# A change to a kernel

A Trainium2 kernel in raw Bass. Each change is traced through the code before it is run; then its result is given, and at the end why.

## The inputs

From the reference program:

~~~python
D_MODEL = 2048
BATCH = 1
SEQ = 512
DEPTH = 1
DEC_BATCH = 8
DEC_SEQ = 1
PAST_LEN = 1024
PAGE_SIZE = 128
HEAD_DIM = 128
MIX_WIDTH = D_MODEL
W_DIFF = MIX_WIDTH // 2
DK_DIFF = HEAD_DIM
DV_DIFF = 2 * HEAD_DIM
H_DIFF = W_DIFF // DV_DIFF
W_DIL = MIX_WIDTH // 4
H_DIL = W_DIL // HEAD_DIM
DILATIONS = ((128, 1), (512, 4), (2048, 16))
MAX_WINDOW = 2048
W_MEM = MIX_WIDTH // 4
H_MEM = W_MEM // HEAD_DIM
N_MEM = 256
IN_WIDTH = 4 * W_DIFF + 4 * W_DIL + 2 * W_MEM
Q_BLOCK = 128
EPS = 1e-6
NEG_INF = -1e30
kernel_name = 'hymba_diff_dilated_mem_decoder_step'
_drawn_inputs = setup_inputs
def setup_inputs(seed: int = 0) -> dict:
    key = jax.random.key(seed)
    ks = jax.random.split(key, 24)
    f = jnp.float32
    n_pages = PAST_LEN // PAGE_SIZE
    n_used = DEC_BATCH * n_pages
    n_pool = n_used + n_used // 4
    win_buf = min(MAX_WINDOW, PAST_LEN)
    nrm = jax.random.normal
    return {
        'x_prompt': nrm(ks[0], (BATCH, SEQ, D_MODEL), f),
        'x_sample': nrm(ks[1], (DEC_BATCH, DEC_SEQ, D_MODEL), f),
        'mem_prompt': nrm(ks[2], (BATCH, N_MEM, D_MODEL), f),
        'cache_k_diff': nrm(ks[3], (DEPTH, n_pool, PAGE_SIZE, H_DIFF, 2, DK_DIFF), f),
        'cache_v_diff': nrm(ks[4], (DEPTH, n_pool, PAGE_SIZE, H_DIFF, DV_DIFF), f),
        'page_table': jax.random.permutation(ks[5], n_pool)[:n_used].reshape(DEC_BATCH, n_pages).astype(jnp.int32),
        'cache_k_win': nrm(ks[6], (DEPTH, DEC_BATCH, win_buf, H_DIL, HEAD_DIM), f),
        'cache_v_win': nrm(ks[7], (DEPTH, DEC_BATCH, win_buf, H_DIL, HEAD_DIM), f),
        'cache_mem_k': nrm(ks[8], (DEPTH, DEC_BATCH, N_MEM, H_MEM, HEAD_DIM), f),
        'cache_mem_v': nrm(ks[9], (DEPTH, DEC_BATCH, N_MEM, H_MEM, HEAD_DIM), f),
        'g_norm': 1.0 + 0.02 * nrm(ks[10], (DEPTH, D_MODEL), f),
        'w_in': nrm(ks[11], (DEPTH, D_MODEL, IN_WIDTH), f) * D_MODEL ** -0.5,
        'lambda_q1': 0.1 * nrm(ks[12], (DEPTH, DK_DIFF), f),
        'lambda_k1': 0.1 * nrm(ks[13], (DEPTH, DK_DIFF), f),
        'lambda_q2': 0.1 * nrm(ks[14], (DEPTH, DK_DIFF), f),
        'lambda_k2': 0.1 * nrm(ks[15], (DEPTH, DK_DIFF), f),
        'g_subln': 1.0 + 0.02 * nrm(ks[16], (DEPTH, DV_DIFF), f),
        'g_mem_norm': 1.0 + 0.02 * nrm(ks[17], (DEPTH, D_MODEL), f),
        'w_mem_kv': nrm(ks[18], (DEPTH, D_MODEL, 2 * W_MEM), f) * D_MODEL ** -0.5,
        'w_out': nrm(ks[19], (DEPTH, MIX_WIDTH, D_MODEL), f) * MIX_WIDTH ** -0.5,
        'g_final': 1.0 + 0.02 * nrm(ks[20], (D_MODEL,), f),
    }
def setup_inputs(seed=0):
    import zlib
    import numpy as np
    out = dict(_drawn_inputs(seed))
    spreads = {}
    factors = {'g_norm': 2.81, 'g_subln': 8.0, 'g_mem_norm': 2.825, 'g_final': 2.868}
    for name, (base, spread) in spreads.items():
        noise = np.random.default_rng([zlib.crc32(name.encode()), seed]).standard_normal(out[name].shape)
        drawn = base * np.exp(spread * noise) if base else spread * noise
        out[name] = __import__('jax').numpy.asarray(drawn.astype(out[name].dtype))
    for name, factor in factors.items():
        out[name] = (out[name] * factor).astype(out[name].dtype)
    return out
~~~

## The kernel

This version passes the check below. Parts that the changes do not touch are left out, as marked.

~~~python
import math
from contextlib import ExitStack
import numpy as np
import concourse.bass as bass
from concourse import mybir
F32 = mybir.dt.float32
F32R = mybir.dt.float32r
I32 = mybir.dt.int32
ALU = mybir.AluOpType
ACT = mybir.ActivationFunctionType
AX_X = mybir.AxisListType.X
P = 128
D_MODEL = 2048
KT = D_MODEL // P
SEQ = 512
NBLK = SEQ // P
DB = 8
TOK = SEQ + DB
HALF = TOK // 2
CUT = 264
WIDE = TOK - CUT
# ... lines 22 to 30 left out
WIN_RING = 8
# ... lines 32 to 36 left out
PAGE_RING = 6
# ... lines 38 to 79 left out
TILES = tiles()
AT = {t: n for n, t in enumerate(TILES)}
# ... lines 82 to 87 left out
def units():
    out, n = [], 0
    while n < N_TILES:
        kind, e, c = TILES[n]
# ... lines 92 to 95 left out
UNITS_OF_TILES = units()
OPS, START, DONE, PAIRS_OF_TILES = [], [], {}, []
for _u, _tiles in enumerate(UNITS_OF_TILES):
    START.append(len(OPS))
    _n_ops = 4 if len(_tiles) == 1 else 2 * len(PRODUCTS)
    OPS += [(_u, _o) for _o in range(_n_ops)]
    DONE[_tiles[0]] = START[_u] + (4 if len(_tiles) == 1 else 12)
    if len(_tiles) == 2:
        DONE[_tiles[1]] = START[_u] + 14
        PAIRS_OF_TILES.append(_u)
# ... lines 106 to 112 stand in the diff
IN_END = START[UNIT_OF[FIRST_OUT]]
FIRST_KEPT = START[UNIT_OF[AT["y", KT - TWICE, 1]]]
FIRST_AGAIN = START[UNIT_OF[AT["y", KT - TWICE, 2]]]
N_SPLITS = FIRST_AGAIN
SUMS_AT = (("S1", 0, -1), ("S1", 1, 0), ("S2", 0, 1), ("S2", 1, 2), ("S3", 0, 4), ("S3", 1, 5), ("S4", 0, 6), ("S4", 1, 7))
PARTS_AT = (("c1", 2), ("C11", 4), ("U", 8), ("X", 8), ("V", 10), ("C22", 10), ("C12", 12), ("C21", 14))
SUM_TURN = {(name, i): j for j, (name, i, _) in enumerate(SUMS_AT)}
SPLIT_AT = {(k, a, i): START[u] + 2 * p + i for u, k in PAIR_AT.items() for p, (a, _) in enumerate(PRODUCTS) for i in range(2)}
SUM_SLOT = {"S1": 0, "S3": 0, "S2": 2, "S4": 2}
RAW_ORDER = (("A11", 0), ("A11", 1), ("A21", 0), ("A22", 0), ("A12", 0), ("A21", 1), ("A22", 1), ("A12", 1))
def raw_loads():
    loads, of_op, of_raw = [], {}, {}
    free = [(-10 + j, j, None) for j in range(WIN_RING)]
    used = [0] * WIN_RING
    for u, tiles in enumerate(UNITS_OF_TILES):
# ... lines 128 to 132 left out
        for what, i in sources:
            free.sort()
            at, slot, event = free.pop(0)
# ... lines 136 to 153 left out
        for p, (a, _) in enumerate(PRODUCTS):
# ... lines 155 to 158 left out
LOADS, LOAD_OF_OP, LOAD_OF_RAW = raw_loads()
SQUARES = ((2, 9), (3, 12), (4, 14), (5, 18))
def cat_slot(kind, h, c):
    return {"qd": 2 * h + c, "qw": 2 * H + h, "qm": 3 * H + h, "gm": 3 * H + h}[kind]
# ... lines 163 to 181 left out
STEPS = att_steps()
GROUPS = (0, 1, 3, 2)
G_TILES = (PAGES, PAGES, 2, 2)
WINDOW, MEMORY = 2, 3
# ... lines 186 to 196 left out
    if UNIT_OF[n] not in PAIR_AT:
# ... lines 198 to 207 left out
def plan():
# ... lines 209 to 212 left out
    def put(s, kind, what=None, cost=0.0, pe=0.0):
        slots[s].append((kind, what))
        load[s] += cost
        span[s] += pe
    for i, s in SQUARES:
        put(s, "squares", i)
        put(s + 1, "scale", i)
    for u in range(N_PREP):
        put(16 + 3 * u // 2, "prep", (1, u), 0.7)
    put(2, "mem", "squares")
    put(7, "mem", "rstd")
    put(11, "consts")
    put(20, "lambda")
    for k, s in enumerate((6, 7, 11, 25)):
        put(s, "xs", k, 0.2)
    for u in range(N_PREP):
        put(29 + u // 2, "prep", (2, u), 0.7)
# ... lines 230 to 238 stand in the diff
            put(Y_NAT_AT(n), "ynat", n, 0.8)
            put(Y_NAT_AT(n) + (2 if c == 0 else 0), "ysq", n)
            if (h, c) == (KT - 1, 1):
                put(s + 2, "mean", 0)
                for k in range(2 * (NBLK - HEAD)):
                    put(s + 3 + 2 * k // (4 - HEAD), "norm", (HEAD + k // 2, k % 2))
                for k, later in enumerate((2, 3, 6, 8)):
                    put(s + later, "ys", k)
    for u, k in PAIR_AT.items():
        for j, (_, _, turn) in enumerate(SUMS_AT):
            put(START[u] + turn, "sum", (k, j))
        for part, turn in PARTS_AT:
            put(START[u] + turn, "part", (k, part))
    put(DONE[AT["qd", 1, 1]] + 1, "qrows", 0)
    put(DONE[AT["qd", 3, 1]] + 1, "qrows", 1)
    put(DONE[AT["qm", 3, 0]] + 2, "qrows", 2)
# ... lines 255 to 257 left out
    for t, (kind, h, i, s) in enumerate(STEPS):
# ... lines 259 to 290 left out
    for kind, what in order:
# ... lines 292 to 301 left out
        else:
# ... lines 303 to 306 left out
            least = DONE[queries[g]] + 4 if kind == "dk" else soft_end[g] + 1
            if kind == "dv":
# ... lines 309 to 312 left out
            while s < least:
                passed += room[s]
                s += 1
            assert s < end, (kind, what, s)
            slots[s].append((kind, what))
            keys_end[g] = s
# ... lines 319 to 331 stand in the diff
    for jobs in slots:
        row = []
        turns = any(kind in ("B", "D", "nat", "qrows", "kvrows") or (kind, what) == ("soft", 1) for kind, what in jobs)
        free = ["tb", "ob"] if turns else ["ob", "tb"]
        waits = any(kind == "C" and STEPS[what][0] == "diff" for kind, what in jobs)
        rank["dk"] = rank["dv"] = 3.5 if waits else 8
        for kind, what in sorted(jobs, key=lambda j: rank.get(j[0], 6)):
            banks = bank.get(kind, "")
            if kind == "mem":
                banks = {"squares": "", "rstd": "ob"}[what]
            if kind == "xs":
                banks = ("tb", "", "ob", "")[what]
            if kind == "ys":
                banks = ("", "ob", "", "tb")[what]
            if kind == "soft":
                banks = ("", "tb", "ob", "ob", "")[what[1]]
# ... lines 348 to 359 left out
PLAN = plan()
USE = {(kind, what): use for jobs in PLAN for kind, what, use in jobs}
SLOT = {(kind, what): s for s, jobs in enumerate(PLAN) for kind, what, _ in jobs}
LAST_STEP = {}
for _t, (_kind, _h, _i, _s) in enumerate(STEPS):
    LAST_STEP[_kind, _h] = _t
NAT_K = [n for n, t in enumerate(TILES) if t[0] in ("mk", "kd", "kw")]
NAT_V = [n for n, t in enumerate(TILES) if t[0] in ("mv", "vd", "vw")]
ORDER_OF = {0: 0, 2: 1, 3: 2, 4: 3, 5: 4}
KEPT_KINDS = ("qd", "qw", "qm", "kd", "kw", "vd", "vw", "gd", "gw")
KEPT = {}
# ... lines 371 to 376 stand in the diff
for _t, _step in enumerate(STEPS):
    if _step[0] != "diff":
        RECS[_t] = len(RECS)
    SCORES_READ[_t] = sum(x[0] != "mem" for x in STEPS[:_t + 1])
Z_FREED, _freed = {}, [0, 0]
for _u, _tiles in enumerate(UNITS_OF_TILES):
# ... lines 383 to 385 left out
assert all(Z_FREED[UNIT_OF[_n]] == _n // 2 + 1 for _n in range(FIRST_OUT))
# ... lines 387 to 391 left out
for _u, _tiles in enumerate(UNITS_OF_TILES):
# ... lines 393 to 409 left out
Q_ROWS = ((0, 4, 0), (4, 4, 1), (12, 4, 0), (8, 4, 1))
# ... lines 411 to 414 left out
for _i, (_, _value, (_g, _b, _tile)) in enumerate(UNITS):
    _before = LANDED[_i - PAGE_RING] if _i >= PAGE_RING else 0
    LANDED.append(_before + (32 if (_g, _tile) == (WINDOW, 1) else 16))
def hybrid_decoder(nc, x_prompt, x_sample, mem_prompt, cache_k_diff, cache_v_diff, page_table, cache_k_win,
# ... lines 419 to 422 left out
    with ExitStack() as ctx:
        def sb(name, shape, dt=F32):
            return ctx.enter_context(nc.sbuf_tensor(name, shape, dt))
        def sem(name):
            return ctx.enter_context(nc.semaphore(name))
# ... lines 428 to 439 left out
        gate = shared("gate", [P, 4 * TOK])
        gate_t = gate[:, :].rearrange("p (k t) -> p k t", k=4)
# ... lines 442 to 479 left out
        cat_t = cat[:, :].rearrange("p (k t) -> p k t", k=KT)
        nat = cat[:, 0:NBLK * D_MODEL].rearrange("p (t f) -> p t f", t=NBLK)
        k_nat = sb("k_nat", [P, 3 * HALF])
        part = k_nat[:, :].rearrange("p (i t) -> p i t", i=3)
        tall = sb("tall", [P, 2, TOK])
# ... lines 485 to 532 left out
        s_raw = [sem(f"weights_loaded{i}") for i in range(WIN_RING)]
        s_hi = sem("weights_hi")
        s_lo = sem("weights_lo")
        s_sum = sem("weights_summed")
        s_quarter = sem("quarter_multiplied")
        s_pact, s_pdve = sem("part_copied"), sem("parts_added")
        s_tadd, s_tsum, s_thi, s_tlo = sem("t_operands_set"), sem("t_chain"), sem("t_operands_hi"), sem("t_operands_lo")
# ... lines 540 to 545 stand in the diff
        s_ofull, s_ofree = sem("out_full"), sem("out_free")
        s_max, s_exp, s_rec, s_probs = sem("row_max"), sem("probs_exp"), sem("probs_rec"), sem("probs_ready")
        s_osq, s_orstd = sem("o_squares"), sem("o_rstd")
        s_kout, s_vout = sem("k_stored"), [sem("v_stored0"), sem("v_stored1")]
        s_mvout = sem("mv_stored")
        s_keep = sem("sample_columns_kept")
        s_lam = sem("lambda_products")
# ... lines 553 to 562 left out
        s_gated = sem("memory_gated")
# ... lines 564 to 611 left out
        def gate_slot(kind, h, c):
            return {"gd": 2 * (h % 2) + c, "gw": 2 * (h % 2)}[kind]
# ... lines 614 to 624 left out
        def wait_raw(engine, load):
            _, _, slot, use, _, _ = LOADS[load]
            engine.wait_ge(s_raw[slot], 16 * use)
# ... lines 628 to 662 left out
        def turned_bank(what):
            use = USE["do", what]
            if "tb" in use:
                return t_ps, s_tfull, s_tfree, use["tb"]
            return o_ps, s_ofull, s_ofree, use["ob"]
# ... lines 668 to 671 left out
        def _(sp):
            def weights(load):
                n, r, slot, _, event, _ = LOADS[load]
# ... lines 675 to 693 left out
            def cache_unit(seq, value, g, b, t):
                slot = seq % PAGE_RING
# ... lines 696 to 742 left out
            def slot(s, jobs):
# ... lines 744 to 842 left out
        def _(pe):
# ... lines 844 to 892 left out
            def quarter(q):
                u, r = OPS[q]
                n = UNITS_OF_TILES[u][0]
                zb = z[u % 2]
# ... lines 897 to 969 left out
            def step_scores(t, use):
                kind, h, i, _ = STEPS[t]
# ... lines 972 to 994 left out
            def step_turn(t, use):
                kind, h, i, _ = STEPS[t]
# ... lines 997 to 1007 left out
            def step_values(t, use):
                kind, h, i, _ = STEPS[t]
# ... lines 1010 to 1051 left out
            def turn_values(g, b):
                i = PAIRS.index((g, b // 2))
                pe.wait_ge(s_unit, UNIT_AT[True, (g, b, G_TILES[g] - 1)] + 1)
                bank, full, free, n = turned_bank((g, b))
# ... lines 1056 to 1071 left out
            def slot(s, jobs):
# ... lines 1073 to 1077 left out
                for kind, what, use in jobs:
# ... lines 1079 to 1107 left out
                    elif kind == "qrows":
                        first, count, _ = Q_ROWS[what]
# ... lines 1110 to 1125 left out
        def _(act):
# ... lines 1127 to 1131 left out
            def squares(i):
# ... lines 1133 to 1138 left out
                nc.scalar.activation(gate[:, 0:D_MODEL], nat[:, i % 4, :], ACT.Square, accum_out=tok_ss[:, i:i + 1]).then_inc(s_ss, 1)
# ... lines 1140 to 1151 left out
            def split_hi(q):
# ... lines 1153 to 1157 left out
                hi, _ = halves(q)
                nc.scalar.activation(hi, raw, ACT.Copy).then_inc(s_hi, 1)
            def evac(n):
# ... lines 1161 to 1164 left out
                act.wait_ge(s_quarter, DONE[n])
                free = s_zfree[u % 2]
                zb = z[u % 2]
                zz = zb[:, :, 0:HALF]
                two = lambda ap: ap.rearrange("p (a t) -> p a t", a=2)
                def parts(dst):
                    nc.scalar.activation(dst[:, CUT:TOK], zb[:, 1, WIDE:2 * WIDE], ACT.Copy)
                    nc.scalar.activation(dst[:, 0:CUT], zb[:, 0, 0:CUT], ACT.Copy).then_inc(s_low, 1)
# ... lines 1173 to 1176 left out
                elif kind[0] == "k":
                    if kind == "kd" and h >= 2:
                        act.wait_ge(s_sfull, USE["A", LAST_STEP["diff", h - 2]]["sb"] + 1)
                    if kind == "kw":
                        act.wait_ge(s_sfull, USE["A", LAST_STEP["diff", 2 + h // 2]]["sb"] + 1)
                    if kind != "kd" or h >= 2:
                        act.wait_ge(s_keep, KEPT["gd", 3, 1] if kind == "kw" else KEPT["gd", h - 1, 1])
                    parts(kT_t[:, key_slot(kind, h, c), :])
                elif kind[0] == "v":
                    prev = NAT_V[NAT_V.index(n) - 1]
                    act.wait_ge(s_tfull, USE["nat", prev]["tb"] + 1)
                    if TILES[prev][0] != "mv":
                        act.wait_ge(s_keep, KEPT[TILES[prev]])
                    parts(tall[:, 0, :])
                elif kind == "gm":
                    if h == 0:
                        act.wait_ge(s_tfull, USE["nat", NAT_V[-1]]["tb"] + 1)
                        act.wait_ge(s_keep, KEPT["vw", 3, 0])
                    if h >= 2:
                        act.wait_ge(s_gated, h - 1)
                    nc.scalar.activation(two(tall[:, h % 2, :]), zz, ACT.Tanh, scale=0.5).then_inc(s_tanh, 1)
                elif kind[0] == "g":
                    if kind == "gd" and h >= 2:
                        act.wait_ge(s_tfree, USE["D", LAST_STEP["diff", h - 2]]["tb"] + 1)
                    if kind == "gw":
                        if h < 2:
                            act.wait_ge(s_tfree, USE["D", LAST_STEP["diff", 2 + h]]["tb"] + 1)
# ... lines 1204 to 1210 stand in the diff
                        parts(tall[:, h % 2, :])
# ... lines 1212 to 1217 stand in the diff
                    act.wait_ge(s_kout, 16 * len(NAT_K))
                else:
                    act.wait_ge(s_pdve, 7 * (k - 1) + 2)
                nc.scalar.activation(part[:, 0, :], product_out(k, 0), ACT.Copy).then_inc(s_pact, 1)
            def operand_hi(j):
                t, half = T_SPLITS[j]
                if j == 0:
                    act.wait_ge(s_ofull, USE["C", LAST_STEP["dil", 3]]["ob"] + 1)
                    act.wait_ge(s_keep, len(KEPT))
# ... lines 1227 to 1232 left out
                nc.scalar.activation(t_hi[t][:, kts, :], t_raw[t][:, kts, :], ACT.Copy).then_inc(s_thi, 1)
            def natural(n, use):
                kind, h, c = TILES[n]
                act.wait_ge(s_tfull, use["tb"] + 1)
                if kind in ("mk", "kd", "kw"):
# ... lines 1238 to 1246 left out
                    nc.scalar.activation(dst, t_ps[:, 0:w], ACT.Copy).then_inc(s_tfree, 1)
                elif kind == "mv":
                    nc.scalar.activation(mv_nat[:, :, h * P:(h + 1) * P], t_ps[:, 0:N_MEM].rearrange("p (t d) -> p t d", t=2),
                                         ACT.Copy).then_inc(s_tfree, 1)
                else:
                    if kind == "vd" and h >= 2:
                        act.wait_ge(s_ofull, USE["C", LAST_STEP["diff", h - 2]]["ob"] + 1)
                        act.wait_ge(s_vout[h % 2], 32)
                    if kind == "vw":
                        before = ("diff", 2 + h) if h < 2 else ("dil", h - 2)
                        act.wait_ge(s_ofull, USE["C", LAST_STEP[before]]["ob"] + 1)
                        act.wait_ge(s_vout[h % 2], 64 if h < 2 else 80)
                    nc.scalar.activation(v_nat[:, h % 2, :, c * P:(c + 1) * P], t_ps[:, :].rearrange("p (t d) -> p t d", t=NBLK),
                                         ACT.Copy).then_inc(s_tfree, 1)
            def sum_values(g, b):
                bank, full, free, n = turned_bank((g, b))
# ... lines 1263 to 1267 left out
                last.then_inc(free, 1)
            def step_exp(t):
                kind, h, i, _ = STEPS[t]
# ... lines 1271 to 1277 left out
            def step_probs(t):
                kind, h, i, _ = STEPS[t]
                if kind != "diff":
                    act.wait_ge(s_rec, RECS[t] + 1)
                    w = N_MEM if kind == "mem" else (i + 1) * P
                    for c in range(1 if kind == "dil" else 2):
                        last = nc.scalar.activation(probs[:, c, 0:w], probs[:, c, 0:w], ACT.Identity,
                                                    scale=st_r[:, t % 2, c:c + 1])
                    last.then_inc(s_probs, 1)
            def step_turn(t, use):
                kind, h, i, _ = STEPS[t]
                w = SEQ if kind == "mem" else (i + 1) * P
                act.wait_ge(s_tfull, use["tb"] + 1)
                nc.scalar.activation(probs_T[:, 0:w], t_ps[:, 0:w], ACT.Copy).then_inc(s_tfree, 1)
            def norm_last(i, half):
# ... lines 1293 to 1295 left out
                nc.scalar.activation(nat[:, i, cols], nat[:, i, cols], ACT.Copy, scale=y_r[:, i:i + 1]).then_inc(s_ylast, 1)
# ... lines 1297 to 1299 left out
            nc.scalar.activation(gmn[:, :], t_ps[:, 0:KT], ACT.Copy).then_inc(s_tfree, 1)
            act.wait_ge(s_tfree, 1)
            for u in range(N_PREP):
                prep_hi(0, u)
                if u in FIRST_SPLITS:
                    split_hi(FIRST_SPLITS.index(u))
            def slot(s, jobs):
                if 2 <= s < N_SPLITS - AHEAD:
                    split_hi(s + AHEAD)
# ... lines 1309 to 1314 stand in the diff
                        operand_hi(what[1])
                    elif kind == "squares":
                        squares(what)
                    elif kind == "mem" and what == "squares":
                        squares(0)
                    elif kind == "consts":
                        act.wait_ge(s_tfull, use["tb"] + 1)
                        nc.scalar.activation(consts[:, :], t_ps[:, 0:38], ACT.Copy).then_inc(s_tfree, 1)
                    elif kind == "lambda":
                        act.wait_ge(s_ofull, use["ob"] + 1)
                        nc.scalar.activation(lam_w[:, 2:4], o_ps[:, 0:2], ACT.Exp).then_inc(s_ofree, 1)
                    elif kind == "prep":
                        if what == (1, 0):
                            act.wait_ge(s_tfree, USE["consts", None]["tb"] + 1)
                        prep_hi(*what)
                    elif kind == "xs" and what == 0:
                        act.wait_ge(s_tfull, use["tb"] + 1)
                        nc.scalar.activation(xs_T[:, :, :].rearrange("p k b -> p (k b)"), t_ps[:, 0:P], ACT.Copy).then_inc(s_tfree, 1)
                    elif kind == "xs" and what == 3:
                        act.wait_ge(s_xst, 2)
                        nc.scalar.activation(act_hi[:, :, SAMPLE], ys_T[:, :, :], ACT.Copy).then_inc(s_xsh, 1)
                    elif kind == "ys" and what == 3:
                        act.wait_ge(s_tfull, use["tb"] + 1)
                        act.wait_ge(s_kvout[1], 16 * 12)
                        nc.scalar.activation(rows[:, 1, :], t_ps[:, 0:P], ACT.Copy).then_inc(s_tfree, 1)
# ... lines 1340 to 1349 left out
                    elif kind == "C" and STEPS[what][0] == "diff":
                        act.wait_ge(s_ofull, use["ob"] + 1)
                        if what >= 1:
                            act.wait_ge(s_tfull, USE["D", what - 1]["tb"] + 1)
                        nc.scalar.activation(o_nat[:, :], o_ps[:, 0:2 * P], ACT.Square,
                                             accum_out=st_q[:, 0, 0:1]).then_inc(s_osq, 1)
                    elif kind in ("qrows", "kvrows"):
# ... lines 1357 to 1363 left out
                        nc.scalar.activation(rows[0:n, place, :], t_ps[0:n, 0:P], ACT.Copy).then_inc(s_tfree, 1)
                    elif kind == "soft" and what[1] == 2:
# ... lines 1366 to 1369 left out
                        nc.scalar.activation(SNEW[:, 0:32], SNEW[:, 0:32], ACT.Exp, scale=SCALE).then_inc(s_dexp, 1)
                    elif kind == "ysq":
                        e = TILES[what][1]
                        act.wait_ge(s_tfree, USE["ynat", what]["tb"] + 1)
                        for k, i in enumerate(Y_BLOCKS[TILES[what][2]]):
# ... lines 1375 to 1380 left out
                            nc.scalar.activation(rows[:, 0, :], nat[:, i, e * P:(e + 1) * P], ACT.Square,
                                                 scale=D_MODEL ** -0.5, accum_out=y_ss[:, i, e:e + 1]).then_inc(s_ysq, 1)
                if IN_END - 3 <= s <= IN_END + 1:
                    if s == IN_END - 3:
                        act.wait_ge(s_tfree, USE["D", LAST_STEP["diff", 3]]["tb"] + 1)
                        act.wait_ge(s_ofree, USE["C", LAST_STEP["dil", 3]]["ob"] + 1)
                        act.wait_ge(s_fin, 3)
                    act.wait_ge(s_quarter, min(s, IN_END))
                    for kt in HEADS_AT[s - (IN_END - 3)]:
                        if kt >= 3 * H:
                            act.wait_ge(s_gated, kt - 3 * H + 1)
                        nc.scalar.activation(act_hi[:, kt, :], cat_t[:, kt, :], ACT.Copy).then_inc(s_chi, 1)
# ... lines 1393 to 1400 left out
        def _(dve):
# ... lines 1402 to 1459 left out
            def weight_sum(k, j):
                name, i, _ = SUMS_AT[j]
# ... lines 1462 to 1471 left out
                if name == "S1":
                    last = nc.vector.tensor_tensor(s1, wait_raw(dve, raw["A21"]), wait_raw(dve, raw["A22"]), ALU.add)
# ... lines 1474 to 1482 left out
            def part_out(k, name):
# ... lines 1484 to 1489 left out
                if name == "C11":
                    dve.wait_ge(s_pact, k + 1)
                    wait_tall(dve, first)
                    nc.vector.tensor_tensor(tall[:, 0, 0:HALF], out, c1, ALU.add).then_inc(s_pdve, 1)
                if name == "U":
                    nc.vector.tensor_tensor(U, out, c1, ALU.add).then_inc(s_pdve, 1)
                if name == "X":
                    dve.wait_ge(s_pdve, 7 * k + 2)
                    nc.vector.tensor_tensor(X, out, U, ALU.add).then_inc(s_pdve, 1)
                if name == "V":
                    nc.vector.tensor_tensor(U, out, U, ALU.add).then_inc(s_pdve, 1)
                if name == "C22":
                    dve.wait_ge(s_pdve, 7 * k + 4)
                    wait_tall(dve, second)
                    nc.vector.tensor_tensor(tall[:, 1, HALF:TOK], out, U, ALU.add).then_inc(s_pdve, 1)
                if name == "C12":
                    nc.vector.tensor_tensor(tall[:, 0, HALF:TOK], out, X, ALU.add).then_inc(s_pdve, 1)
                if name == "C21":
                    nc.vector.tensor_tensor(tall[:, 1, 0:HALF], out, U, ALU.add).then_inc(s_pdve, 1)
            def operand_add(j):
# ... lines 1510 to 1512 left out
                if kt < H:
                    dve.wait_ge(s_ofree, USE["C", LAST_STEP["dil", kt]]["ob"] + 1)
                if kt >= 6:
                    dve.wait_ge(s_ofull, USE["C", LAST_STEP["dil", 3]]["ob"] + 1)
# ... lines 1517 to 1519 left out
                if kt >= H:
                    dve.wait_ge(s_gated, kt - H + 1)
# ... lines 1522 to 1532 left out
                                        ALU.subtract).then_inc(s_tlo, 1)
            def evac(n):
                kind, h, c = TILES[n]
                if kind[0] == "m":
                    dve.wait_ge(s_quarter, DONE[n])
                    dve.wait_ge(s_ofree, USE["mem", "rstd"]["ob"] + 1)
                    if kind == "mv" and h >= 1:
# ... lines 1540 to 1568 stand in the diff
                tp = t % 2
                w = N_MEM if kind == "mem" else (i + 1) * P
                nc_ = 1 if kind == "dil" else 2
                dve.wait_ge(s_sfull, use["sb"] + 1)
                if kind != "mem":
                    bi = bias_index(kind, h)
                    dve.wait_ge(s_bias[bi % 2], 16 * (bi // 2 + 1))
                for c in range(nc_):
                    if kind == "mem":
                        last = nc.vector.reduce_max(st_m[:, tp, c:c + 1], s_ps[:, c, 0:w], AX_X)
                    else:
                        last = nc.vector.tensor_tensor_reduce(probs[:, c, 0:w], s_ps[:, c, 0:w], bias[:, bi % 2, SEQ - w:SEQ],
                                                              1.0, LOWEST, ALU.add, ALU.max, st_m[:, tp, c:c + 1])
                if kind == "mem":
# ... lines 1583 to 1587 left out
            def step_probs(t, use):
                kind, h, i, _ = STEPS[t]
# ... lines 1590 to 1597 left out
                else:
# ... lines 1599 to 1603 left out
                    nc.vector.scalar_tensor_tensor(probs[:, 0, 0:w], probs[:, 1, 0:w], st_r[:, tp, 2:3], probs[:, 0, 0:w],
                                                   ALU.mult, ALU.add).then_inc(s_probs, 1)
            def step_out(t, use):
                kind, h, i, _ = STEPS[t]
                if kind == "diff":
                    dve.wait_ge(s_orstd, t + 1)
                    nc.vector.tensor_scalar(o_nat[:, :], o_ps[:, 0:2 * P], st_q[:, 1, 0:1], None, ALU.mult).then_inc(s_ofree, 1)
                elif kind == "dil":
                    n = AT["gw", h, 0]
                    dve.wait_ge(s_zfree[n % 2], n // 2 + 1)
                    dve.wait_ge(s_ofull, use["ob"] + 1)
                    cols = slice(i * P, (i + 1) * P)
                    nc.vector.scalar_tensor_tensor(cat_t[:, 2 * H + h, cols], o_ps[:, 0:P], 0.5, gate_t[:, gate_slot("gw", h, 0), cols],
                                                   ALU.mult, ALU.mult).then_inc(s_ofree, 1)
                else:
                    dve.wait_ge(s_ofull, use["ob"] + 1)
                    nc.vector.tensor_copy(cat_t[:, 3 * H + h, 2 * i * P:2 * (i + 1) * P], o_ps[:, 0:2 * P]).then_inc(s_ofree, 1)
            def step_gate(t, use):
                kind, h, i, _ = STEPS[t]
                n = AT["gd", h, 1]
                dve.wait_ge(s_zfree[n % 2], n // 2 + 1)
                dve.wait_ge(s_zfree[(n - 1) % 2], (n - 1) // 2 + 1)
# ... lines 1626 to 1632 left out
            def key_unit(g, b, t):
                i = ROWS.index((g, b))
                slot = done[0] % PAGE_RING
                s3 = scores_of(g)
                dve.wait_ge(s_qbc[i % 2], 16 * (i // 2 + 1))
                dve.wait_ge(s_page[slot], LANDED[done[0]])
# ... lines 1639 to 1645 left out
            def value_unit(g, b, t):
                i = PAIRS.index((g, b // 2))
                slot = done[0] % PAGE_RING
                acc = v_acc[:, 2 * (i % 2) + b % 2, :]
                if t == 0 and i >= 2:
                    before_g, before_p = PAIRS[i - 2]
                    _, full, _, n = turned_bank((before_g, 2 * before_p + b % 2))
# ... lines 1653 to 1728 left out
            def finish(k, use):
                if k == 0:
                    _, _, free, last_use = turned_bank((WINDOW, DB - 1))
# ... lines 1732 to 1745 left out
                if k == 1:
# ... lines 1747 to 1749 left out
                    nc.vector.tensor_tensor(M1[:, 0:32].rearrange("p (h b) -> p h b", b=DB), l3[:, :, 0, :], l3[:, :, 1, :],
                                            ALU.add).then_inc(s_ofree, 1)
                if k == 2:
# ... lines 1753 to 1758 left out
                    dve.wait_ge(s_keep, KEPT["gw", 3, 0])
                    nc.vector.tensor_tensor(cat_t[:, 0:8, SAMPLE], o_s[:, 0:8, :], g_s[:, 0:8, :], ALU.mult).then_inc(s_fin, 1)
                    nc.vector.scalar_tensor_tensor(cat_t[:, 8:12, SAMPLE], o_s[:, 8:12, :], 0.5, g_s[:, 8:12, :],
                                                   ALU.mult, ALU.mult).then_inc(s_fin, 1)
            def times_g(n):
                _, e, c = TILES[n]
# ... lines 1765 to 1771 left out
            def y_add(n, use):
                _, e, c = TILES[n]
# ... lines 1774 to 1777 left out
                nc.vector.tensor_tensor(nat[:, a:b, cols], nat[:, a:b, cols], t_ps[:, a * P:b * P].rearrange("p (t f) -> p t f", f=P),
                                        ALU.add).then_inc(s_tfree, 1)
            def mean(half):
                dve.wait_ge(s_ysq, YSQ[N_TILES - TWICE] if half == 0 else YSQ[N_TILES])
                i, j = ((HEAD, NBLK), (0, HEAD))[half]
                nc.vector.tensor_reduce(y_sum[:, i:j], y_ss[:, i:j, :], AX_X, ALU.add).then_inc(s_yr, 1)
            def norm(i, half):
# ... lines 1785 to 1788 left out
            def square_last():
                e = KT - 1
                dve.wait_ge(s_tfree, USE["ynat", N_TILES - 1]["tb"] + 1)
                dve.wait_ge(s_pdve, 7 * len(PAIRS_OF_TILES))
                nc.vector.tensor_tensor_reduce(part[:, 0, 0:P], nat[:, 1, e * P:(e + 1) * P], nat[:, 1, e * P:(e + 1) * P],
                                               1.0 / D_MODEL, 0.0, ALU.mult, ALU.add, y_ss[:, 1, e:e + 1]).then_inc(s_ysq, 1)
# ... lines 1795 to 1807 left out
            def memory_squares():
                for chunk in range(4):
                    dve.wait_ge(s_mtok[chunk], 16)
                nc.vector.tensor_tensor_reduce(v_nat[:, :, :, :].rearrange("p a b c -> p (a b c)"), nat[:, 1, :], nat[:, 1, :], 1.0, 0.0,
                                               ALU.mult, ALU.add, tok_ss[:, 1:2]).then_inc(s_ss1, 1)
            def memory_rstd(use):
# ... lines 1814 to 1817 left out
                dve.wait_ge(s_ofull, use["ob"] + 1)
                nc.vector.tensor_copy(r_mem[:, :], o_ps[:, 0:N_MEM]).then_inc(s_ofree, 1)
            def lambda_products():
                dve.wait_ge(s_tfree, USE["consts", None]["tb"] + 1)
# ... lines 1822 to 1824 left out
            def lambda_out(use):
                dve.wait_ge(s_ofree, use["ob"] + 1)
                link(nc.vector.tensor_tensor(lam_w[:, 4:5], lam_w[:, 3:4], lam_w[:, 2:3], ALU.subtract))
                nc.vector.tensor_scalar(lam_w[:, 5:6], lam_w[:, 4:5], -LAM_INIT, None, ALU.add).then_inc(s_neglam, 1)
            def slot(s, jobs):
                if 2 <= s < N_SPLITS - AHEAD:
                    split_lo(s + AHEAD)
                for kind, what, use in jobs:
                    if kind == "evac":
# ... lines 1834 to 1839 stand in the diff
                        else:
                            memory_rstd(use)
                    elif kind == "consts":
                        lambda_products()
                    elif kind == "lambda":
                        lambda_out(use)
                    elif kind == "scale":
# ... lines 1847 to 1853 left out
                    elif kind == "sum":
# ... lines 1855 to 1900 left out
        def _(pool):
# ... lines 1902 to 1929 left out
            def y_sample_add(n):
                e = TILES[n][1]
                wait_tile(pool, n)
                nc.gpsimd.tensor_tensor(ys_T[:, e, :], tall[:, e % 2, SAMPLE], xs_T[:, e, :], ALU.add).then_inc(s_ys, 1)
# ... lines 1934 to 1938 left out
            def slot(s, jobs):
                for kind, what, use in jobs:
                    if kind == "squares":
                        token_rstd(what)
                    elif kind == "mem" and what == "squares":
                        token_rstd(0)
                    elif kind == "xs" and what == 2:
                        pool.wait_ge(s_ofree, use["ob"] + 1)
                        sample_rstd(s_xsp)
                    elif kind == "ys" and what == 1:
                        pool.wait_ge(s_ofree, use["ob"] + 1)
                        sample_rstd(s_ysn)
                    elif kind == "ynat" and TILES[what][2] != 2:
# ... lines 1952 to 1958 stand in the diff
                        pool.wait_ge(s_osq, t + 1)
                        link(nc.gpsimd.tensor_scalar(st_q[:, 1, 1:2], st_q[:, 0, 0:1], 1.0 / (2 * P), EPS, ALU.mult, ALU.add))
                        if t >= 1:
                            pool.wait_ge(s_ofree, USE["C", t - 1]["ob"] + 1)
                        nc.gpsimd.tensor_tensor(st_q[:, 1, 0:1], st_q[:, 1, 1:2], power[:, 0:1], ALU.pow).then_inc(s_orstd, 1)
                    elif kind == "fin" and what == 1:
                        pool.wait_ge(s_ofree, use["ob"] + 1)
                        link(nc.gpsimd.tensor_scalar(M1[:, 0:32], M1[:, 0:32], 1.0 / (2 * P), EPS, ALU.mult, ALU.add))
                        nc.gpsimd.tensor_tensor(M1[:, 32:64], M1[:, 0:32], power[:, 0:32], ALU.pow).then_inc(s_finp, 1)
            for s, jobs in enumerate(PLAN):
                slot(s, jobs)
# ... lines 1970 to 1991 left out
~~~

## The check

Each version is built for the chip and then run in the instruction-level simulator with its race detector on. The run must end, and the outputs must be finite and agree with the reference within bounds. A version can fail by a data race, a semaphore race, a deadlock, NaN or inf, wrong values, a read of memory that it has not written, or a refusal by the build. The simulator fills memory that was never written with NaN and refuses most reads of bytes that still belong to an earlier tile. The race detector takes semaphore waits and drains, with what follows from them, as order. Queue order serves between TensorE's matmuls and transposes, except in the row-tile case below; on another engine it does not order a compute instruction's write after an earlier compute instruction's read, whatever the distance. It also counts as data races, when nothing orders them, two engines on one PSUM bank and 32-partition quadrant, reads included; two matmuls from different row tiles of one tiling mode into one bank and quadrant; and two Pool instructions in which different Q7 cores both read or both write the same 16 partitions, the cores being counted from each operand's start partition. A wait on an engine's compute instruction covers its earlier compute instructions. Most reads of SBUF or PSUM bytes last written under another tensor's name are refused, padding included.

## Change 1, to the kernel above

~~~diff
--- before.py
+++ after.py
@@ -106,7 +106,7 @@
 N_OPS = len(OPS)
 def joined(n):
     kind, _, c = TILES[n]
-    return len(UNITS_OF_TILES[UNIT_OF[n]]) == 1 and (kind[0] in "qkv" or (kind == "y" and c == 0))
+    return len(UNITS_OF_TILES[UNIT_OF[n]]) == 1 and (kind[0] in "qkv" or kind in ("gd", "gw") or (kind == "y" and c == 0))
 UNIT_OF = {n: u for u, tiles in enumerate(UNITS_OF_TILES) for n in tiles}
 PAIR_AT = {u: k for k, u in enumerate(PAIRS_OF_TILES)}
 IN_START = START[UNIT_OF[FIRST_IN]]
@@ -230,9 +230,11 @@
     for n, (kind, h, c) in enumerate(TILES):
         s = DONE[n]
         if UNIT_OF[n] not in PAIR_AT:
-            put(s + (4, 1)[n] if n < 2 else s, "evac", n, 0.65 if kind in ("gd", "gw") else 1.3 if kind == "gm" else 0.0)
+            put(s + (4, 1)[n] if n < 2 else s, "evac", n, 1.3 if kind == "gm" else 0.0)
         if joined(n):
             put(s + 1, "low", n, 0.45)
+            if kind[0] == "g":
+                put(s + 2, "gate", n, 0.8)
         if kind in ("mk", "mv", "kd", "kw", "vd", "vw"):
             put(s + (6, 3)[n] if n < 2 else s + (2 if n < FIRST_IN else 1), "nat", n)
         if kind == "y":
@@ -319,13 +321,13 @@
             done += cost(kind, what)
     fin0 = max(summed[WINDOW, DB - 1], DONE[AT["vw", 3, 0]] + 2)
     for k in range(3):
-        put(max(fin0 + (0, 3, 5)[k], DONE[AT["gw", 3, 0]] + (0, 0, 1)[k]), "fin", k, 0.8)
+        put(max(fin0 + (0, 3, 5)[k], DONE[AT["gw", 3, 0]] + (0, 0, 3)[k]), "fin", k, 0.8)
     assert STEPS[-1][3] + 3 < IN_END - 4 and fin0 + 5 < IN_END - 10
     for j, (kt, turn) in enumerate(T_ADDS):
         put(IN_END + turn, "T", ("add", j))
     for j in range(len(T_SPLITS)):
         put(IN_END + T_SPLIT_AT[j], "T", ("split", j))
-    rank = {"low": 0, "ynat": 5.5, "norm": 8, "evac": 0, "part": 0, "sum": 0, "P": 1, "B": 2, "D": 3, "C": 4, "A": 5, "do": 7, "dk": 8, "dv": 8}
+    rank = {"low": 0, "gate": 0, "ynat": 5.5, "norm": 8, "evac": 0, "part": 0, "sum": 0, "P": 1, "B": 2, "D": 3, "C": 4, "A": 5, "do": 7, "dk": 8, "dv": 8}
     used = {"tb": 1, "ob": 0, "sb": 0}
     bank = {"consts": "tb", "lambda": "ob", "nat": "tb", "ynat": "tb", "qrows": "tb", "kvrows": "tb", "A": "sb", "B": "tb", "C": "ob", "D": "tb"}
     out = []
@@ -371,6 +373,7 @@
 for _tile in TILES:
     if _tile[0] in KEPT_KINDS:
         KEPT[_tile] = len(KEPT) + 1
+GATES = {n: i for i, n in enumerate(n for n, t in enumerate(TILES) if t[0] in ("gd", "gw"))}
 LOWS = {n: i for i, n in enumerate(n for n in range(N_TILES) if joined(n))}
 TANHS = {n: i for i, n in enumerate(n for n, t in enumerate(TILES) if t[0][0] == "g")}
 RECS, SCORES_READ = {}, {}
@@ -540,6 +543,7 @@
         s_zfree = [sem("z0_free"), sem("z1_free")]
         s_tanh = sem("gate_tanh")
         s_low = sem("low_part_copied")
+        s_glow = sem("gate_low_part_added")
         s_bias = [sem("bias_loaded0"), sem("bias_loaded1")]
         s_sfull, s_sfree = sem("scores_full"), sem("scores_free")
         s_tfull, s_tfree = sem("turned_full"), sem("turned_free")
@@ -1204,7 +1208,7 @@
                         else:
                             act.wait_ge(s_ofree, USE["C", LAST_STEP["dil", h - 2]]["ob"] + 1)
                     act.wait_ge(s_keep, KEPT[kind, h, c] - 1)
-                    nc.scalar.activation(two(gate_t[:, gate_slot(kind, h, c), :]), zz, ACT.Tanh, scale=0.5).then_inc(s_tanh, 1)
+                    nc.scalar.activation(gate_t[:, gate_slot(kind, h, c), CUT:TOK], zb[:, 1, WIDE:2 * WIDE], ACT.Copy).then_inc(s_low, 1)
                 else:
                     wait_tall(act, n)
                     if c == 0:
@@ -1212,6 +1216,12 @@
                     else:
                         a, b = Y_COLS[c]
                         nc.scalar.activation(tall[:, h % 2, a:b], zb[:, c - 1, 0:b - a], ACT.Copy).then_inc(free, 1)
+            def gate_tanh(n):
+                kind, h, c = TILES[n]
+                zb, slot = z[n % 2], gate_t[:, gate_slot(kind, h, c), :]
+                act.wait_ge(s_glow, GATES[n] + 1)
+                nc.scalar.activation(slot[:, 0:CUT], zb[:, 0, 0:CUT], ACT.Tanh, scale=0.5)
+                nc.scalar.activation(slot[:, CUT:TOK], zb[:, 1, 0:WIDE], ACT.Tanh, scale=0.5).then_inc(s_tanh, 1)
             def part_copy(k):
                 act.wait_ge(s_quarter, START[PAIRS_OF_TILES[k]] + 2)
                 if k == 0:
@@ -1309,6 +1319,8 @@
                 for kind, what, use in jobs:
                     if kind == "evac":
                         evac(what)
+                    elif kind == "gate":
+                        gate_tanh(what)
                     elif kind == "part" and what[1] == "c1":
                         part_copy(what[0])
                     elif kind == "T" and what[0] == "split":
@@ -1540,29 +1552,39 @@
                         dve.wait_ge(s_tfull, USE["nat", n - 1]["tb"] + 1)
                     dst = mk_T[:, h, :] if kind == "mk" else tall[:, 0, 0:N_MEM]
                     nc.vector.tensor_tensor(dst, z[n % 2][:, n // 2 % 2, 0:N_MEM], r_mem[:, :], ALU.mult).then_inc(s_zfree[n % 2], 1)
-                if kind[0] != "g":
+                if kind != "gm":
                     return
-                slot = tall[:, h % 2, :] if kind == "gm" else gate_t[:, gate_slot(kind, h, c), :]
+                slot = tall[:, h % 2, :]
                 dve.wait_ge(s_tanh, TANHS[n] + 1)
                 two = slot.rearrange("p (a t) -> p a t", a=2)
                 nc.vector.scalar_tensor_tensor(two, two, 1.0, z[n % 2][:, :, 0:HALF], ALU.add, ALU.mult).then_inc(s_zfree[n % 2], 1)
-                if kind == "gm":
-                    dve.wait_ge(s_zfree[n % 2], n // 2 + 1)
-                    dve.wait_ge(s_ofree, USE["C", LAST_STEP["mem", 3]]["ob"] + 1)
-                    _, _, free, last_use = turned_bank((WINDOW, DB - 1))
-                    dve.wait_ge(free, last_use + 1)
-                    out = cat_t[:, cat_slot(kind, h, c), :]
-                    nc.vector.scalar_tensor_tensor(out, out, 0.5, slot, ALU.mult, ALU.mult).then_inc(s_gated, 1)
+                dve.wait_ge(s_zfree[n % 2], n // 2 + 1)
+                dve.wait_ge(s_ofree, USE["C", LAST_STEP["mem", 3]]["ob"] + 1)
+                _, _, free, last_use = turned_bank((WINDOW, DB - 1))
+                dve.wait_ge(free, last_use + 1)
+                out = cat_t[:, cat_slot(kind, h, c), :]
+                nc.vector.scalar_tensor_tensor(out, out, 0.5, slot, ALU.mult, ALU.mult).then_inc(s_gated, 1)
+            def gate_out(n):
+                kind, h, c = TILES[n]
+                zb, slot = z[n % 2], gate_t[:, gate_slot(kind, h, c), :]
+                dve.wait_ge(s_tanh, TANHS[n] + 1)
+                nc.vector.scalar_tensor_tensor(slot[:, 0:CUT], slot[:, 0:CUT], 1.0, zb[:, 0, 0:CUT], ALU.add, ALU.mult)
+                nc.vector.scalar_tensor_tensor(slot[:, CUT:TOK], slot[:, CUT:TOK], 1.0, zb[:, 1, 0:WIDE],
+                                               ALU.add, ALU.mult).then_inc(s_zfree[n % 2], 1)
             def low_add(n):
                 kind, h, c = TILES[n]
                 u = UNIT_OF[n]
+                dve.wait_ge(s_low, LOWS[n] + 1)
+                if kind[0] == "g":
+                    low = gate_t[:, gate_slot(kind, h, c), CUT:TOK]
+                    nc.vector.tensor_tensor(z[u % 2][:, 1, 0:WIDE], low, z[u % 2][:, 1, 0:WIDE], ALU.add).then_inc(s_glow, 1)
+                    return
                 if kind[0] == "q":
                     tile = cat_t[:, cat_slot(kind, h, c), CUT:TOK]
                 elif kind[0] == "k":
                     tile = kT_t[:, key_slot(kind, h, c), CUT:TOK]
                 else:
                     tile = tall[:, h % 2 if kind == "y" else 0, CUT:TOK]
-                dve.wait_ge(s_low, LOWS[n] + 1)
                 nc.vector.tensor_tensor(tile, tile, z[u % 2][:, 1, 0:WIDE], ALU.add).then_inc(s_zfree[u % 2], 1)
             def step_max(t, use):
                 kind, h, i, _ = STEPS[t]
@@ -1834,6 +1856,8 @@
                         evac(what)
                     elif kind == "low":
                         low_add(what)
+                    elif kind == "gate":
+                        gate_out(what)
                     elif kind == "mem":
                         if what == "squares":
                             memory_squares()
@@ -1952,7 +1976,7 @@
                         y_sample_add(what)
                     elif kind == "mean":
                         y_rstd(what)
-                    elif kind == "evac" and TILES[what] in KEPT:
+                    elif kind in ("low", "gate") and (kind == "gate") == (what in GATES) and TILES[what] in KEPT:
                         keep(what)
                     elif kind == "C" and STEPS[what][0] == "diff":
                         t = what
~~~

### Trace

1. The hunks in order.
- `joined` admits `gd` and `gw`, which changes LOWS and the users of `joined`.
- `plan` moves gate cost from "evac" to "low" at DONE+1 and a new "gate" job at DONE+2.
- The lower bound of "fin" 2 goes from DONE+1 to DONE+3 of `gw` 3, and "gate" gets rank 0.
- GATES and semaphore `s_glow` are new.
- ScalarE `evac` of a gate is now a copy of z bank 1 columns 256:512 into gate columns 264:520, raising `s_low`.
- `gate_tanh` and its dispatch are added on ScalarE.
- Of the gates, VectorE `evac` now handles only `gm`; `gate_out`, a gate branch in `low_add`, and a dispatch are added.
- Pool `keep` moves from "evac" to "low" or "gate".

2. Shapes. CUT=264 and TOK=520, so WIDE=256. `zb[:, 1, WIDE:2 * WIDE]` has 256 columns, as has `CUT:TOK`. Bank 1 holds two partial products for columns 264..519, and bank 0 holds columns 0..263. `low_add` writes their sum into bank 1 columns 0:256, and tanh then reads 264 and 256 columns. Every operand pair matches.

3. Does the PE fill z in this layout for gates? The old gate read `zb[:, :, 0:HALF]`, 260 columns per bank; the new one needs the joined layout. The lines of `quarter` that choose it are left out. The q, k and v tiles already get this layout, and `joined(n)` is the predicate that names it. No printed line contradicts the switch.

4. Operand rules. The `low_add` branch on VectorE reads one SBUF and one PSUM tensor and writes fp32 PSUM. The Trainium skill's PSUM page allows VectorE fp32 writes there and one PSUM tensor input. In `gate_out` there is likewise one SBUF and one PSUM input. VectorE does not change has_written bits, but the sum is read only by engines before the bank's next group, and that group opens with `start=True`, so no matmul adds onto it.

5. One gate tile n, DONE = s.
- Slot s: ScalarE waits `s_quarter >= DONE[n]`, copies, raises `s_low` to LOWS[n]+1.
- Slot s+1: VectorE waits that value, adds in place, raises `s_glow` to GATES[n]+1.
- Slot s+2: ScalarE waits `s_glow`, runs two tanhs, the second raising `s_tanh`. VectorE waits TANHS[n]+1, runs two operations, the second raising `s_zfree`.

Is a bank ever read by two engines at once? Each handoff between ScalarE and VectorE has a semaphore on the last access, and a wait covers earlier instructions. The PE writes the same z only after `s_zfree`, two tiles later. Nothing overlaps.

6. Same-engine hazards. Tanh overwrites gate columns 264:520, written by ScalarE's copy and read by `low_add`: `s_glow` follows both. `gate_out` reads bank 1, which VectorE itself wrote: the wait on `s_tanh` passes through `s_glow`, so the read is ordered. Its in-place slot update reads tanh output behind the same wait. Tanh's write of columns 0:264 follows evac's waits on `s_tfree`, `s_ofree` and `s_keep` on the same queue, so the old readers of the slot are finished.

7. Counts. `s_low` rises once per joined tile, in tile order: `parts` for q, k, v and y with c=0, and the new copy for gates. Does `mk` count? `kind[0]` is "m", so no. First gate: GATES=0, waits for 1. Last, `gw` 3: index 11 if there are eight `gd` and four `gw` tiles, waits for 12. TANHS covers gd, gw and gm. A following gm evac lies at s+4 or later, after the gate's tanh at s+2, so order holds. `s_zfree` still gets one increment per gate, from VectorE, so `n // 2 + 1` remains valid. z[n % 2] and z[u % 2] agree before FIRST_OUT, as the printed assert and the old code's mixed use indicate.

8. Names: is z bank 1 read under another name? No, the same z tensors are used. The gate columns are written before each reader: 264:520 by the copy before `low_add`, then 0:264 and 264:520 by tanh, then by `gate_out`.

9. Pool `keep`. For q, k, v the "low" job matches because `what in GATES` is false; for gates only "gate" matches. So each KEPT tile is kept once: all KEPT_KINDS, `qm` included, are joined in the input part. Order: gate keep at s+2, next tile's keep at s+5 or later. ScalarE's next evac at s+4, with `KEPT - 1` or `KEPT["gd", h - 1, 1]`, comes after the keep at s+2. The body of `keep` is left out; it needs the tile's final release, and VectorE issues that in the same slot at rank 0. No cycle appears.

10. Could VectorE wait on its own later release? `step_gate` waits for `s_zfree` of `gd` h, 1, and dil `step_out` waits for `gw`. The release now sits at DONE+2 instead of DONE. A D job of head h in a slot before DONE[gd]+2, or a dil C before DONE[gw]+2, would block the queue for good. `att_steps` and the C and D placements are left out. In the same slot ranks settle it: gate 0, D 3, C 4. The printed bounds let head h-2's steps run until head h's keys and gates, so steps trail their tiles. This is the open place.

11. "fin" 2 waits `s_keep` for KEPT["gw", 3, 0]. That keep needs `gate_out` at DONE+2 and fin 2 is now at DONE+3 or later, so VectorE has already issued its part. At DONE+1 it would have blocked. ScalarE waits for `s_fin` 3 only at IN_END-3, with the gm tiles in between.

12. Planner load. Each gate now costs 0.45+0.8 instead of 0.65, 0.6 more over 12 tiles, about 7.2 in total. `assert s < end` for dk and dv could trip, but the room values are left out. One more semaphore is added; the total cannot be formed.

13. Forecast. Every new handoff is carried by a counted semaphore. The riskiest new access is tanh's read of bank 1 after VectorE's in-place sum, closed by `act.wait_ge(s_glow, GATES[n] + 1)`. What remains is a VectorE self-wait if an unseen step sits too early, and, less likely, a planner assert. The printed lines point to a pass.

Verdict before the run: it passes the check (chance of passing: 75 in 100).

### Result

The version passed the check. It also gave the right result on a Trainium2 chip.

## Why change 1 passed

A near version deadlocked:

~~~text
DeadlockException: Deadlock detected!
simulate(): machine quiescent with 14 timeline(s) still parked — deadlock:
  Core 0: DVE waits for PL, PL waits for ACT, ACT waits for DVE.
  Core 0: DVE is stuck at I-16884 (TensorScalarPtr, kernel.py:1632): o_rstd (Sem165) is 3 and must be >= 4. PL I-19924 (TensorTensor, kernel.py:1987) would add 1, but comes 3 instructions after I-19919, where PL is stuck; 12 more instructions would add to it.
  Core 0: PL is stuck at I-19919 (TensorCopy, kernel.py:1950): z1_free (Sem148) is 13 and must be >= 14. ACT I-15555 (Activation, kernel.py:1218) would add 1, but comes 1013 instructions after I-13987, where ACT is stuck; 22 more instructions would add to it.
[cut]
~~~

From that version to this one:

~~~diff
--- before.py
+++ after.py
@@ -322,5 +322,5 @@
     fin0 = max(summed[WINDOW, DB - 1], DONE[AT["vw", 3, 0]] + 2)
     for k in range(3):
-        put(max(fin0 + (0, 3, 5)[k], DONE[AT["gw", 3, 0]] + (0, 0, 1)[k]), "fin", k, 0.8)
+        put(max(fin0 + (0, 3, 5)[k], DONE[AT["gw", 3, 0]] + (0, 0, 3)[k]), "fin", k, 0.8)
     assert STEPS[-1][3] + 3 < IN_END - 4 and fin0 + 5 < IN_END - 10
     for j, (kt, turn) in enumerate(T_ADDS):
@@ -1977,5 +1977,5 @@
                     elif kind == "mean":
                         y_rstd(what)
-                    elif kind == "evac" and TILES[what] in KEPT:
+                    elif kind in ("low", "gate") and (kind == "gate") == (what in GATES) and TILES[what] in KEPT:
                         keep(what)
                     elif kind == "C" and STEPS[what][0] == "diff":
~~~

The easiest break was the order of Pool's queue. Pool runs `keep` in program order with `s_orstd` work. A gate's last release of z now comes from `gate_out` at DONE+2, where VectorE's old `evac` released it at DONE. The changed condition, `kind in ("low", "gate") and (kind == "gate") == (what in GATES)`, moves a gate's `keep` to that "gate" job. There "gate" has rank 0 and "C" rank 4, so VectorE issues the release, and Pool the `keep`, before either reaches a C of that slot. Any earlier C precedes both.

The near version still ran `keep` on "evac". Pool stopped at I-19919 with z1_free 13, needing 14. Its `s_orstd` increment, I-19924, stood 3 instructions behind. VectorE stopped at I-16884 in `step_out`, with o_rstd 3, needing 4, so it could not go on. The missing release is likely a `gate_out` queued behind that instruction; the message names only a later ScalarE add, itself behind ScalarE's wait for VectorE.

The deciding rule comes from the code and the message: an in-order queue must not wait for a release that another queue issues only after work that needs a later instruction of this queue. In the passing kernel before the change, a gate's release and its `keep` shared the "evac" job, also rank 0, ahead of any C in the slot.

The trace in hindsight. The forecast was right. Step 9 decided it: it placed a gate's `keep` with its final release, "in the same slot at rank 0". It never named the other half of the cycle, a diff C whose `step_out` waits for `s_orstd`, raised by Pool behind `keep`. Step 10 looked for VectorE waiting on its own later release, a different cycle. 

Steps 3, 9, 10 and 12 rested partly on left-out lines: `quarter`, the body of `keep`, `att_steps` with the placements, and the room values. The pass settles these for the simulator: no D or C job blocks on a late release, no planner assert trips, and the joined layout gives right values. The chip result also supports the layout.

To carry over. When a buffer's final release moves to a later job, check every engine that waits for it in order: nothing the releasing engine needs first may stand behind that wait.
